# A change to a kernel

A Trainium2 kernel in Tile. Each change is traced through the code before it is run; then its result is given, and at the end why.

## The inputs

From the reference program:

~~~python
D_MODEL = 1024
BATCH = 1
SEQ = 1024
DEPTH = 2
EPS = 1e-6
ROPE_THETA = 10000.0
MASK_VALUE = -1e30
DN_HEADS = 4
DN_DK = 128
DN_DV = 128
DN_CONV = 4
DN_CHUNK = 64
SC_CHANNELS = 512
SC_CONV = 3
HG_HEADS = 4
HG_DK = 128
HG_DV = 128
HG_CHUNK = 64
SWA_PATTERNS = ((128, 1), (512, 4), (2048, 16))
SWA_HEADS = 4
SWA_DH = 128
FFN_HIDDEN = -(-8 * D_MODEL // (3 * 256)) * 256
DN_W = DN_HEADS * DN_DK
DN_VW = DN_HEADS * DN_DV
AB_SPLITS = (2 * DN_W + DN_VW, DN_VW, DN_HEADS, DN_HEADS, SC_CHANNELS, SC_CHANNELS, SC_CHANNELS)
AB_IN = sum(AB_SPLITS)
AB_OUT = DN_VW + SC_CHANNELS
HG_W = HG_HEADS * HG_DK
HG_VW = HG_HEADS * HG_DV
SWA_W = len(SWA_PATTERNS) * SWA_HEADS * SWA_DH
CD_SPLITS = (HG_W, HG_W, HG_VW, HG_VW, SWA_W, SWA_W, SWA_W)
CD_IN = sum(CD_SPLITS)
CD_OUT = HG_VW + SWA_HEADS * SWA_DH
N_EVEN = (DEPTH + 1) // 2
N_ODD = DEPTH // 2
kernel_name = 'hybrid_deltanet_shortconv_hgrn2_dilated_swa'
_drawn_inputs = setup_inputs
def setup_inputs(seed: int = 0) -> dict:
    key = jax.random.key(seed)
    keys = iter(jax.random.split(key, 24))
    f32 = jnp.float32
    def dense(shape, fan_in):
        return jax.random.normal(next(keys), shape, f32) * (fan_in ** -0.5)
    def gain(shape):
        return 1.0 + 0.02 * jax.random.normal(next(keys), shape, f32)
    x = jax.random.normal(next(keys), (BATCH, SEQ, D_MODEL), f32)
    norm_mix_g = gain((DEPTH, D_MODEL))
    norm_ffn_g = gain((DEPTH, D_MODEL))
    norm_final_g = gain((D_MODEL,))
    ab_w_in = dense((N_EVEN, D_MODEL, AB_IN), D_MODEL)
    dn_conv_w = dense((N_EVEN, DN_CONV, 2 * DN_W + DN_VW), DN_CONV)
    dn_a_log = jnp.log(jax.random.uniform(next(keys), (N_EVEN, DN_HEADS), f32, 1.0, 16.0))
    dt = jnp.exp(jax.random.uniform(next(keys), (N_EVEN, DN_HEADS), f32, math.log(1e-3), math.log(1e-1)))
    dn_dt_bias = dt + jnp.log(-jnp.expm1(-dt))
    dn_norm_g = gain((N_EVEN, DN_DV))
    sc_conv_w = dense((N_EVEN, SC_CONV, SC_CHANNELS), SC_CONV)
    ab_w_out = dense((N_EVEN, AB_OUT, D_MODEL), AB_OUT)
    cd_w_in = dense((N_ODD, D_MODEL, CD_IN), D_MODEL)
    hg_lower_bounds = 0.1 * jax.random.normal(next(keys), (N_ODD, HG_W), f32)
    hg_norm_g = gain((N_ODD, HG_DV))
    cd_w_out = dense((N_ODD, CD_OUT, D_MODEL), CD_OUT)
    ffn_w_gate = dense((DEPTH, D_MODEL, FFN_HIDDEN), D_MODEL)
    ffn_w_up = dense((DEPTH, D_MODEL, FFN_HIDDEN), D_MODEL)
    ffn_w_down = dense((DEPTH, FFN_HIDDEN, D_MODEL), FFN_HIDDEN)
    return {'x': x, 'norm_mix_g': norm_mix_g, 'norm_ffn_g': norm_ffn_g, 'norm_final_g': norm_final_g,
            'ab_w_in': ab_w_in, 'dn_conv_w': dn_conv_w, 'dn_a_log': dn_a_log, 'dn_dt_bias': dn_dt_bias,
            'dn_norm_g': dn_norm_g, 'sc_conv_w': sc_conv_w, 'ab_w_out': ab_w_out,
            'cd_w_in': cd_w_in, 'hg_lower_bounds': hg_lower_bounds, 'hg_norm_g': hg_norm_g,
            'cd_w_out': cd_w_out, 'ffn_w_gate': ffn_w_gate, 'ffn_w_up': ffn_w_up, 'ffn_w_down': ffn_w_down}
def setup_inputs(seed=0):
    import zlib
    import numpy as np
    out = dict(_drawn_inputs(seed))
    spreads = {}
    factors = {'norm_ffn_g': 3.262, 'norm_final_g': 2.998, 'dn_norm_g': 7.178, 'hg_norm_g': 8.0}
    for name, (base, spread) in spreads.items():
        noise = np.random.default_rng([zlib.crc32(name.encode()), seed]).standard_normal(out[name].shape)
        drawn = base * np.exp(spread * noise) if base else spread * noise
        out[name] = jnp.asarray(drawn.astype(out[name].dtype))
    for name, factor in factors.items():
        out[name] = (out[name] * factor).astype(out[name].dtype)
    return out
~~~

## The kernel

This version passes the check below. Parts that the changes do not touch are left out, as marked.

~~~python
from contextlib import ExitStack
import numpy as np
import concourse.bass as bass
import concourse.tile as tile
from concourse import mybir
from concourse._compat import with_exitstack
F32 = mybir.dt.float32
F32R = mybir.dt.float32r
I32 = mybir.dt.int32
AF = mybir.ActivationFunctionType
ALU = mybir.AluOpType
PSUM = bass.MemoryType.PSUM
DRAM = bass.MemoryType.DRAM
MULT, ADD, SUB, MAX, MIN = ALU.mult, ALU.add, ALU.subtract, ALU.max, ALU.min
P = 128
T_LEN = 1024
DM = 1024
KT = DM // P
NH = 2
HT = 512
# ... lines 21 to 23 left out
NF = 22
KH = KT // 2
ND = 4 * (NF // 2) * P
SB = 256
PAIRS = [(None, h) for h in range(4)] + [(p, h) for p in (1, 2, 0) for h in range(4)]
VSETS = (8, 10, 44, 46)
# ... lines 30 to 37 left out
    for layer in range(2):
        n += [("g", layer, f) for f in range(NF)] + [("u", layer, f) for f in range(NF)]
    return {k: i for i, k in enumerate(n)}
W_AT = weight_chunks()
@with_exitstack
def hybrid_trunk_kernel(ctx: ExitStack, tc: tile.TileContext, x_t, w_all, w_down, w_ba, vecs, c_f, c_i, c_rope, out):
    nc = tc.nc
    V, S, G, T = nc.vector, nc.scalar, nc.gpsimd, nc.tensor
    dma = nc.sync.dma_start
    def pool(name, side="left", space=None):
        kw = {} if space is None else {"space": space}
        if space is None:
            kw["side"] = side
        if space is not DRAM:
            kw["reuse_waits"] = "tile"
        return tc.tile_pool(name=name, bufs=1, **kw)
    hnp = ctx.enter_context(pool("hnp"))
    ring = ctx.enter_context(pool("ring", side="right"))
# ... lines 56 to 73 left out
    def psu():
        return ps.tile([P, HT], F32, tag="u", name="psu", bufs=3)
    def psm():
        return ps.tile([P, HT], F32, tag="m", name="psm", bufs=3)
    def split(hi, lo, src, eng=V):
        S.copy(hi, src)
        eng.tensor_tensor(lo, src, hi.bitcast(F32), op=SUB)
    def unit():
        return ring.tile([P, 2, DM], F32R, tag="w", name="w", bufs=4)
# ... lines 83 to 86 left out
            raw = ring.tile([P, DM], F32, tag="raw", name="raw", bufs=2)
# ... lines 88 to 94 left out
    def mm3(o, terms, first=True, last=True, late=False, **kw):
# ... lines 96 to 109 left out
    def proj(w, hn, order=range(KT), o=None, first=True, last=True, late=False):
        o = psu() if o is None else o
        mm3(o, [(w[0][:, k, :], w[1][:, k, :], hk(hn, 0, k), hk(hn, 1, k)) for k in order], first, last, late)
        return o
    def quarter(pool_=None, name="hn"):
        p, n = (hnp, 8) if pool_ is None else (pool_, 6)
        return tuple(p.tile([P, KH, HT], F32R, tag="hn", name=name + "hl"[z], bufs=n) for z in range(2))
# ... lines 117 to 119 left out
    vsum = dr.tile([4, 2, P, DM], F32, name="vsum")
    class Trunk:
# ... lines 122 to 129 left out
        def begin(self, half, src, ds=range(KT)):
# ... lines 131 to 136 left out
        def at(self, half, d):
            return self.h[half][d // KH][:, d % KH, :]
        def piece(self, half, d, eng=None, cols=ALL, n=None, alone=True):
# ... lines 140 to 153 left out
        def sums(self, half, cols=ALL, ahead=0):
# ... lines 155 to 177 left out
        def rms(self, half, cols=ALL, ahead=0):
# ... lines 179 to 198 left out
        def scale(self, half, row, pb, ks=range(KT)):
# ... lines 200 to 202 left out
        def norm(self, half, row, dg=None):
            pb = self.spread(self.rms(half) if dg is None else dg)
            hn = [quarter(), quarter()]
# ... lines 206 to 209 left out
    def splits(q, src, ks=((0, 2), (2, 4)), eng=V):
# ... lines 211 to 220 left out
    class Up:
        def __init__(self, layer, left):
# ... lines 223 to 225 left out
            self.sums_d = dr.tile([4, P, ND], F32, name=f"sd{layer}")
# ... lines 227 to 233 left out
        def raw(self, kind, f, spare=False):
            t = self.left.tile([P, DM], F32, tag="spare", name="raw", bufs=1) if spare else \
                ring.tile([P, DM], F32, tag="raw", name="raw", bufs=2)
# ... lines 237 to 242 left out
        def part(self, f, src, left, right, later=None, u=None):
# ... lines 244 to 261 left out
        def sums_late(self, a, b, s):
            G.tensor_tensor(b[:, :HT], a[:, :HT], b[:, :HT], op=SUB)
            G.tensor_tensor(a[:, HT:], a[:, HT:], s[:, :HT], op=SUB)
# ... lines 265 to 272 left out
        def prod(self, o, f, name, b, first=True, last=True, ks=range(KH), late=False):
            w = self.units[f][name]
            mm3(o, [(w[0][:, k, :], w[1][:, k, :], b[0][:, k, :], b[1][:, k, :]) for k in ks], first, last, late,
                skip_group_check=True)
        def p1(self, f, b, late=False):
            self.x[f] = psu()
            self.prod(self.x[f], f, "a11", b, late=late)
# ... lines 280 to 282 left out
        def snap(self, f):
            g = self.g1[f] = self.gate()
            S.copy(g, self.x[f])
# ... lines 286 to 294 left out
        def p5(self, f, t1, z):
            self.z[f] = z
            self.prod(z, f, "s1", t1, late=f == 2)
        def kept(self, left, name):
            if left:
                return self.scratch(name)
            return self.right.tile([P, HT], F32, tag="kr", name=name, bufs=2)
        def p6(self, f, t2):
            self.prod(self.x[f], f, "s2", t2, first=False)
            s = self.u2[f] = self.kept(f < 3, "u2")
            S.copy(s, self.x[f])
        def p7(self, f, t3):
            self.prod(self.x[f], f, "s3", t3, first=False)
        def add22(self, f):
            c = self.c22[f] = self.kept(f >= 3, "c22")
            S.copy(c, self.x[f])
            V.tensor_tensor(c, c, self.z[f], op=ADD)
        def hidden(self):
            return self.right.tile([P, HT], F32, tag="hid", name="hid", bufs=4)
        def end21(self, f, t4):
            x = self.x.pop(f)
            self.prod(x, f, "a22", t4, first=False)
            h = self.first.pop() if self.first else self.hidden()
            V.tensor_tensor(h, self.g1.pop(f), x, op=MULT)
            dma(self.hid[0, f], h)
            self.tiles[f] = [h]
        def end12(self, f, b22):
            z = self.z.pop(f)
            self.prod(z, f, "s4", b22, first=False)
            del self.units[f]
            h = self.hidden()
            V.tensor_tensor(h, self.u2.pop(f), z, op=ADD)
            S.activation(h, h, AF.Silu)
            G.tensor_tensor(h, h, self.c22.pop(f), op=MULT)
            self.late.append(lambda: dma(self.hid[1, f], h))
            self.tiles[f].append(h)
        def end(self, f, t4, b22):
            self.end21(f, t4)
            self.end12(f, b22)
            self.late.pop()()
# ... lines 335 to 340 left out
        def combine(self, f):
            g = f - NF // 2
            if g < 0:
                h0, h1 = self.tiles.pop(f)
                V.tensor_tensor(h0, h1, h0, op=SUB)
                dma(self.ts[0, f], h0)
                return
            (h0, h1), (t2, t3) = self.tiles.pop(f), self.mid.pop(f)
            V.tensor_tensor(t2, h1, t2, op=SUB)
            V.tensor_tensor(t3, h1, t3, op=SUB)
            V.tensor_tensor(h0, h0, t2, op=SUB)
# ... lines 352 to 379 stand in the diff
            self.part(f, src, left, right, todo.append, u)
            return todo[0]
        def run(self, tr, row, b11, b21, hx, close, left, right):
            E = mybir.EngineType
            with tc.manual_schedule(engines={E.PE, E.DVE, E.Activation, E.Pool}):
                b22, t3, t4 = self.turn(tr, row, b11, b21, hx, close, left, right)
            t1, t2 = self.t12
            with tc.manual_schedule(engines={E.PE, E.DVE, E.Activation, E.Pool, E.SP}):
                self.p7(2, t3)
                for f in range(3, NF - 1):
                    self.pair(f, b11, b21, b22, t1, t2, t3, t4)
                self.last_pair(b11, b21, b22, t1, t2, t3, t4, hx)
# ... lines 392 to 398 stand in the diff
            if f == 3:
                a, b, s = self.w3
                self.sums_late(a, b, s)
                self.combine(0)
                self.part_b(3, s)
# ... lines 404 to 418 left out
            if f > 3:
                self.block_load()
            s = self.sums(an, bn)
            self.end21(f - 1, t4)
# ... lines 423 to 435 stand in the diff
            self.part_c(n, bn)
            self.a = an
            self.p7(f, t3)
        def last_pair(self, b11, b21, b22, t1, t2, t3, t4, hx):
            f = NF - 1
            raws = []
            def spare():
                return self.left.tile([P, DM], F32, tag="spare", name="raw", bufs=1)
            def other():
                return self.left.tile([P, DM], F32, tag="s", name="raw", bufs=1)
            def turn():
                return ring.tile([P, DM], F32, tag="raw", name="raw", bufs=2)
# ... lines 448 to 451 left out
            def operand(p=None):
                raw, n = raws.pop(0)
                q = (p or hnp).tile([P, KH, HT], F32R, tag="hn", name="hidq", bufs=6 if p else 8)
                split(q[:, 0:n, :], q[:, 2:2 + n, :], raw)
                self.lead.append(q)
            def ask_w(raw):
                i = len(self.lead_w) * DM
                dma(raw, w_down[self.layer][0, 0][:, i:i + DM])
                self.lead_w.append(raw)
            def weight(i):
                u = unit()
                split(u[:, 0, :], u[:, 1, :], self.lead_w[i])
                self.lead_w[i] = u
            self.p1(f, b11)
            ask(0, spare())
            ask(1, other())
            self.add22(f - 1)
# ... lines 469 to 476 left out
            ask_w(spare())
            self.add11(f, g)
            self.gate11(f)
            self.end21(f - 1, t4)
# ... lines 481 to 484 left out
            self.end12(f - 1, b22)
            operand()
            ask_w(turn())
            self.late.pop()()
# ... lines 489 to 491 left out
            ask_w(spare())
# ... lines 493 to 496 left out
            self.add22(f)
# ... lines 498 to 501 left out
            x = self.bank = psu()
            for k in range(NF // 2):
                w, b = self.lead_w[k // 8], self.lead[k // 2]
                c = slice(k % 8 * P, k % 8 * P + P)
                mm3(x, [(w[:, 0, c], w[:, 1, c], b[:, k % 2, :], b[:, 2 + k % 2, :])], k == 0, k == NF // 2 - 1,
                    skip_group_check=True)
            self.end(f, t4, b22)
        def turn(self, tr, row, b11, b21, hx, close, left, right):
            def sub(eng, dst, x, y):
                eng.tensor_tensor(dst, x, y, op=SUB)
            xa = hx.tile([P, 2, DM], F32, tag="hn", name="xa", bufs=6)
            xu = hx.tile([P, 2, DM], F32R, tag="hn", name="xu", bufs=6)
            for i, kind in enumerate("gu"):
# ... lines 515 to 517 left out
            u0, g0 = (ring.tile([P, DM], F32, tag="raw", name="raw", bufs=2) for _ in range(2))
# ... lines 519 to 522 left out
            split(xu[:, 0, :], xu[:, 1, :], sa)
# ... lines 524 to 547 left out
            t1, b22 = quarter(name="t1"), quarter(name="b22")
# ... lines 549 to 629 left out
    class Local(Up):
        def __init__(self, left):
# ... lines 632 to 634 left out
            self.b12 = dr.tile([P, KH, HT], F32, name="b12")
# ... lines 636 to 677 left out
        def decay(self, f, step):
# ... lines 679 to 698 left out
            else:
                y, c = self.decays[u][1:]
                if step == 4:
                    V.tensor_tensor(c, c, y, op=SUB)
                elif step == 5:
                    S.activation(y, y, AF.Exp, scale=-1.0)
                elif step == 6:
# ... lines 706 to 713 left out
        def rope(self, f, i, half, src):
            r = (None, 4, 16)[PAIRS[f][0]]
            t = slice(half * HT, (half + 1) * HT)
            sw = self.right.tile([P, HT], F32, tag="sw", name="sw", bufs=2)
            S.copy(sw[0:64], src[64:128])
            S.copy(sw[64:128], src[0:64])
# ... lines 720 to 731 left out
        def copy22(self, f):
            c = self.c22[f] = self.right.tile([P, HT], F32, tag="c", name="c", bufs=2)
            S.copy(c, self.x[f])
        def add22(self, f):
            c = self.c22.pop(f)
            if self.turned(f):
                b = self.c22[f] = psm()
                V.tensor_tensor(b, c, self.z[f], op=ADD)
            else:
                V.tensor_tensor(c, c, self.z[f], op=ADD)
                self.silu2(f, 1, c, c)
        def rope22(self, f):
            if f in self.c22:
                self.rope(f, 1, 1, self.c22.pop(f))
            else:
                self.flush()
# ... lines 748 to 759 left out
        def end21(self, f, t4):
            self.prod(self.x[f], f, "a22", t4, first=False)
# ... lines 762 to 768 left out
        def end12(self, f, b22):
            self.prod(self.z[f], f, "s4", b22, first=False)
            del self.units[f]
# ... lines 772 to 783 left out
        def run(self, tr, row, b11, b21, hx, close, left, right):
            self.early(hx)
            E = mybir.EngineType
            engines = {E.PE, E.DVE, E.Activation, E.Pool}
            with tc.manual_schedule(engines=engines):
                b22, t3, t4 = self.turn(tr, row, b11, b21, hx, close, left, right)
            t1, t2 = self.t12
            with tc.manual_schedule(engines=engines | {E.SP}):
# ... lines 792 to 817 stand in the diff
            split(u[:, 0, :], u[:, 1, :], self.vraw[i])
            self.vu.append(u if i >= 14 else u.rearrange("p z (k e) -> p z k e", k=2))
        def rows(self, last, b11, b21, b22, t1, t2, t3, t4):
            def prod(o, i, q, j, ks=range(KH), first=False, end=False):
                t = slice(j * P, (j + 1) * P)
                mm3(o, [(q[0][:, k, t], q[1][:, k, t], self.vu[i + k // 2][:, 0, k % 2], self.vu[i + k // 2][:, 1, k % 2])
                        for k in ks], first, end, skip_group_check=True)
            def store(i, half, j, tile):
# ... lines 826 to 898 stand in the diff
                    store(3, 1, j, u2[j])
# ... lines 900 to 915 stand in the diff
            self.copy22(f - 1)
            self.decay(f - 1, 2)
            self.decay(f - 1, 3)
            if not last:
# ... lines 920 to 926 stand in the diff
            self.part_b(f, self.s)
            self.sums_late(self.a, self.b, self.s)
            self.p2(f, b21, psm())
            g = self.snap(f)
            self.rope22(f - 1)
            self.decay(f - 1, 5)
            self.decay(f, 0)
            self.end21(f - 1, t4)
# ... lines 935 to 938 left out
            self.end12(f - 1, b22)
            self.p6(f, t2)
            self.rope21(f - 1)
            self.part_d(f, self.a)
# ... lines 943 to 948 stand in the diff
            self.decay(f - 1, 7)
# ... lines 950 to 957 stand in the diff
                self.a, self.b = an, bn
            if f == 3:
                self.bounds()
            self.store()
            self.p7(f, t3)
        def early(self, hx):
            def sub(eng, dst, x, y):
                eng.tensor_tensor(dst, x, y, op=SUB)
            xa = hx.tile([P, 2, DM], F32, tag="hn", name="xa", bufs=6)
            xu = hx.tile([P, 2, DM], F32R, tag="hn", name="xu", bufs=6)
            u0, g0 = (ring.tile([P, DM], F32, tag="raw", name="raw", bufs=2) for _ in range(2))
            dma(g0, self.source("g", 0))
            for i, kind in enumerate("gu"):
# ... lines 971 to 978 left out
            split(xu[:, 0, :], xu[:, 1, :], sa)
# ... lines 980 to 986 left out
        def turn(self, tr, row, b11, b21, hx, close, left, right):
            def sub(eng, dst, x, y):
                eng.tensor_tensor(dst, x, y, op=SUB)
# ... lines 990 to 996 left out
            self.prod(y, 0, "a12", b21, last=False, ks=(0,))
            dg = tr.inverse(*parts)
            lows[1]()
            self.prod(y, 0, "a12", b21, first=False, ks=(1, 2, 3))
            pb = tr.spread(dg)
            tr.scale(1, row, pb, range(KH))
# ... lines 1003 to 1007 left out
            self.snaps = left("snaps")
            (a0, b0), (a1, b1) = tr.h[0], tr.h[1]
            lo, hi = slice(0, 2), slice(2, 4)
            t1, b22 = quarter(name="t1"), quarter(name="b22")
# ... lines 1012 to 1019 left out
            def high(t, src, cs=(lo, hi)):
                for c in cs:
                    S.copy(t[0][:, c, :], src[:, c, :])
# ... lines 1023 to 1027 left out
            s = self.left.tile([P, DM], F32, tag="s", name="ws", bufs=1)
            sub(G, s[:, HT:], ga[:, HT:], sa[:, :HT])
            dma(self.b12, a1)
# ... lines 1031 to 1034 left out
            tr.scale(1, row, pb, range(KH, KT))
# ... lines 1036 to 1045 left out
            high(b22, b1)
# ... lines 1047 to 1101 left out
    def down(layer, up, tr, hx, hr, src, step, after):
# ... lines 1103 to 1108 left out
            raw = ring.tile([P, DM], F32, tag="raw", name="raw", bufs=2)
# ... lines 1110 to 1115 left out
            q = p.tile([P, KH, HT], F32R, tag="hn", name="hidq", bufs=b)
# ... lines 1117 to 1120 left out
        def add(half, d, o, cols=ALL, done=True):
# ... lines 1122 to 1162 left out
        for n, (w_src, _, banks, new, then) in enumerate(products):
            ops[n + 1] = []
            ws = {} if n else dict(enumerate(up.lead_w))
            def at(t):
# ... lines 1167 to 1200 left out
    def out_proj(name, cat_d, tr, src, order, half, hp, ahead=None):
# ... lines 1202 to 1226 left out
        for d0, n in ((0, 4), (4, 2), (6, 2)) if layer and not half else ((0, 2), (2, 2), (4, 2), (6, 2)):
            late = d0 == 4 and w is not None
# ... lines 1229 to 1245 left out
    def mixer_ab(hn, rb, hp, tr, first, later, second, close, wba, steps):
# ... lines 1247 to 1261 left out
        def lead(o, half, carry=None):
# ... lines 1263 to 1269 left out
        sums = psm()
# ... lines 1271 to 1287 left out
        def terms(i, ks, wz, hz, first=False, last=False):
# ... lines 1289 to 1299 left out
        terms(1, ka, 0, 0, first=True)
        terms(1, ka, 0, 1)
        terms(1, ka, 1, 0)
        for ks in (kb[0:2], kb[2:4]):
# ... lines 1304 to 1309 left out
        os3.append(proj(wk(wvz, 0), hn[0], (0, 1), last=False))
        u, raw = later
# ... lines 1312 to 1314 left out
        proj(wk(wvz, 0), hn[0], (2,), os3[2], first=False, last=False)
        r = tr.inverse(*parts)
        proj(wk(wvz, 0), hn[0], (3, 4, 5), os3[2], first=False, last=False)
        pb = tr.spread(r)
        proj(wk(wvz, 0), hn[0], (6, 7), os3[2], first=False)
# ... lines 1320 to 1333 left out
        proj(wk(wqk, 1), hn[1], range(1, KT), early[1, 1], first=False)
# ... lines 1335 to 1337 left out
        with ExitStack() as es:
# ... lines 1339 to 1444 left out
            if True:
                ap_ = ea.enter_context(pool("apool", side="right"))
                def at(tag, shape=(HT,), bufs=2, p=ap_):
# ... lines 1448 to 1520 left out
                def step(u, i):
# ... lines 1522 to 1524 left out
                    elif k == "A" and waiting:
# ... lines 1526 to 1603 left out
            def delta(yd, xd, load_al, load_cx):
# ... lines 1605 to 1744 left out
                def levels(c):
                    fs = [(f, n, i % 2) for i, (f, n) in enumerate(
                        ((level4, c + 1), (level3, c + 2), (level2, c + 3), (level1, c + 4))) if 0 <= n < 8]
                    if fs:
# ... lines 1749 to 1757 left out
                        for _, g in gs:
# ... lines 1759 to 1789 left out
            work, left = small(), [0]
            def tick():
                left[0] -= 1
                if left[0] < 1:
                    left[0] = next(work, 1000)
            with tc.manual_schedule(engines={mybir.EngineType.PE}):
                left[0] = next(work)
                short_conv(tick)
                next(steps)
                for _ in work:
                    pass
    def mixer_cd(hn, hp, qkd, wv):
# ... lines 1802 to 1805 left out
        with ExitStack() as es:
# ... lines 1807 to 1810 left out
            def c4(ap):
                return ap.rearrange("p (c t) -> p c t", c=4)
            wp = es.enter_context(pool("swa", side="right"))
            attn = hl("attn", (4, P))
            G.memset(attn, 0.0)
# ... lines 1816 to 1824 stand in the diff
                    dma(z, qkd[None, h][i, :, half * HT:(half + 1) * HT])
                vt = hl("vt", (4, P), 2)
                dma(vt, scr_v[3, half * HT:(half + 1) * HT, h * P:(h + 1) * P].rearrange("(c p) d -> p c d", p=P))
                raws[h, half].append(vt)
            def hgrn(h, half, states):
# ... lines 1830 to 1834 left out
                def decayed(bs):
# ... lines 1836 to 1842 left out
                    V.tensor_tensor(mb[:, :, 1, :], bb[:, :, 1, :], ref, op=SUB)
                    if bs > 1:
                        V.tensor_tensor(mb[:, :, 0, :], ref, bb[:, :, 0, :], op=SUB)
# ... lines 1846 to 1852 left out
                def blocks(od, a, x):
                    for c in range(4):
                        for r in range(4):
                            z = slice(c * P + r * 32, c * P + (r + 1) * 32)
# ... lines 1857 to 1865 left out
                blocks(od[:, 0:P], kk, q)
                for i, m in enumerate(ms):
                    blocks(od[:, (i + 1) * P:(i + 2) * P], m, m)
# ... lines 1869 to 1875 left out
                for i in range(2):
                    blocks(od[:, i * P:(i + 1) * P], ms[i], ms[i])
# ... lines 1878 to 1890 left out
                for r in (0, 64):
                    for e in range(2):
                        S.copy(attn[r:r + 32, e::2, r + 32:r + 64],
                               od[r + e * 32:r + e * 32 + 32, 2 * P:2 * P + 64].rearrange("p (c t) -> p c t", c=2))
                for r in range(2):
                    S.copy(attn[0:64, r::2, 64:128],
                           od[r * 64:(r + 1) * 64, 3 * P:4 * P].rearrange("p (c t) -> p c t", c=2))
                for r in range(4):
                    z = slice(r * 32, (r + 1) * 32)
# ... lines 1900 to 1906 left out
                V.tensor_tensor(b3, b3[:, :, P - 1:P].to_broadcast([P, 4, P]), b3, op=SUB)
# ... lines 1908 to 1914 left out
                S.copy(kt, c4(o))
# ... lines 1916 to 1958 left out
            def hgrn_gates(tick):
                ws = [wload(("cd", 12 + 2 * i), ("cd", 13 + 2 * i)) for i in range(2)]
                for h in range(4):
                    for half in range(NH):
                        while done_c[0] <= 2 * h + half:
                            next(hg_chain, None)
                        oc = hl("oc")
                        dma(oc, scr_g[half, h])
                        xg = hl("xg", bufs=2)
# ... lines 1968 to 1974 stand in the diff
                def part(o, tt, ks):
                    t = slice(tt % 4 * P, tt % 4 * P + P)
                    mm3(o, [(hk(hn[tt // 4], 0, k)[:, t], hk(hn[tt // 4], 1, k)[:, t], v[k // 2][:, 0, k % 2],
                             v[k // 2][:, 1, k % 2]) for k in ks], ks[0] == 0, ks[-1] == KT - 1)
                def put(tt, o):
                    vs = tl("sw", bufs=2)
                    S.copy(vs, o)
# ... lines 1982 to 1991 stand in the diff
                if (h, p) == (1, 0):
                    with tc.issue_after(gate_store[0]):
                        return swa_qk_now(h, p)
                return swa_qk_now(h, p)
# ... lines 1996 to 2006 left out
            def values(h, p):
                vp = tl("vp", (8, P), 2)
                sv = scr_v[p][:, h * P:(h + 1) * P]
                if p == 0:
                    dma(vp, sv.rearrange("(j i) d -> i j d", i=P))
                elif p == 1:
                    s4 = sv.rearrange("(b i r) d -> i b r d", b=2, r=4)
                    v4 = vp.rearrange("i (r b) d -> i b r d", b=2)
                    for b in range(2):
                        dma(v4[:, b], s4[:, b])
                else:
                    s4 = sv.rearrange("(i j e) d -> e i j d", j=8, e=2)
                    for e in range(2):
                        for b in range(2):
                            r = (e + b) % 2 * 64
                            dma(vp[r:r + 64, b::2], s4[e][:, b::2])
                return vp
            class Attend:
                def __init__(self, h, p, q, k, vp):
                    self.h, self.p, self.q, self.k, self.vp = h, p, q, k, vp
# ... lines 2027 to 2029 left out
                def blocks(self, n):
                    a = 0
                    for j in (2 * n, 2 * n + 1):
                        m = self.tiles[j]
                        yield j, j % 4, m, slice(a, a + m * P)
                        a += m * P
                def scores(self, n):
# ... lines 2037 to 2039 left out
                    for j, jj, m, z in self.blocks(n):
# ... lines 2041 to 2048 left out
                    for j, jj, m, z in self.blocks(n):
# ... lines 2050 to 2054 left out
                def short_scores(self):
# ... lines 2056 to 2064 left out
                    for j in range(8):
                        z = slice(j * 64, (j + 1) * 64)
# ... lines 2067 to 2070 left out
                def short_flip(self, n):
# ... lines 2072 to 2074 left out
                    for i in range(2):
                        pt = self.pt[n + i] = diag[i]
                        copy, z = (V.tensor_copy if i else S.copy), o[:, i * P:(i + 1) * P]
                        with tc.high_priority(offset=200):
                            copy(pt[0:64, 0:256].rearrange("p (a t) -> p a t", t=64)[:, 0::3],
                                 z[0:64].rearrange("p (a t) -> p a t", t=64))
                            copy(pt[64:128, 128:192], z[64:128, 0:64])
# ... lines 2082 to 2181 left out
            late, wanted, heads = [], [], []
# ... lines 2183 to 2185 left out
            def local():
                line = [None, None]
                while True:
                    nxt = None
# ... lines 2190 to 2211 left out
            def tick(cost):
                live = done_c[0] < 8, bool(wanted or heads or busy[0])
                for i in range(2):
                    credit[i] = min(credit[i] + rate[i] * cost, 3.0 if live[i] else 1.0)
                while credit[0] >= 1 and done_c[0] < 8:
                    credit[0] -= 1
                    next(hg_chain, None)
                while credit[1] >= 1 and (wanted or heads or busy[0]):
                    credit[1] -= 1
                    next(loc)
# ... lines 2222 to 2235 left out
    mes = ExitStack()
    hp = mes.enter_context(pool("mix"))
    HALVES = slice(0, HT), slice(HT, DM)
    w0, w1 = ((unit(), ring.tile([P, DM], F32, tag="raw", name="raw", bufs=2)) for _ in range(2))
# ... lines 2240 to 2247 left out
    hn = [[quarter(), quarter()] for _ in range(NH)]
# ... lines 2249 to 2252 left out
        S.activation(hi, x, AF.Copy, scale=g)
        V.scalar_tensor_tensor(lo, x, g, hi.bitcast(F32), op0=MULT, op1=SUB)
    def second(step, ds=None, r=[]):
# ... lines 2256 to 2260 left out
        elif step == 2:
            r.append(tr.sums(1))
        elif step == 3:
            r.append(tr.inverse(*r.pop()))
        else:
            S.copy(rb[1], tr.spread(r.pop()))
    def coming(name):
        u, raw = unit(), ring.tile([P, DM], F32, tag="raw", name="raw", bufs=2)
        dma(raw, w_all[W_AT[name]])
        return u, raw
    def arrived(u, raw):
        split(u[:, 0, :], u[:, 1, :], raw)
# ... lines 2273 to 2278 left out
    ordered.enter_context(tc.manual_schedule(engines={E.PE, E.DVE, E.Activation}))
# ... lines 2280 to 2286 left out
    tr.load(0, x_t[0], range(4, KT))
    dma(cf[:, 0:P], c_f[:, 0:P])
    wraw, wba = hp.tile([P, KT, 8], F32, name="wba_raw"), hp.tile([P, KT, 32], F32, name="wba")
    dma(wraw, w_ba)
    G.memset(wba, 0.0)
    def half_arrived(w, c):
        u, raw = w
        split(u[:, 0, c], u[:, 1, c], raw[:, c])
# ... lines 2295 to 2299 left out
    first = [[w0[0], w1[0]], []]
# ... lines 2301 to 2303 left out
    ring.tile([P, 24], F32, name="pad")
# ... lines 2305 to 2307 left out
    for d in range(5, KT):
# ... lines 2309 to 2311 left out
    V.tensor_tensor(wba[:, :, 0:8], wraw, vec[:, R_MIX:R_MIX + KT, None].to_broadcast([P, KT, 8]), op=MULT)
    squares(0, range(3, KT))
    later = w1
    residual = x_t
    def finish(half, dg):
        pb = tr.spread(dg)
        for k in range(KT):
            tr.scale(half, R_FIN, pb, (k,))
            if k % 2:
                dma(out[half, k - 1:k + 1].rearrange("k p t -> p k t"), tr.h[half][k // KH][:, k % KH - 1:k % KH + 1, :])
    def gain(half, d, cols=ALL):
        h = tr.at(half, d)[:, cols]
        S.activation(h, h, AF.Copy, scale=vec[:, R_FIN + d:R_FIN + d + 1])
    def scaled(half, cols, pb, ks=((0, 2), (2, 4), (4, 6), (6, 8))):
        for a, b in ks:
            h = tr.h[half][a // KH][:, a % KH:a % KH + b - a, cols]
            V.tensor_tensor(h, h, pb[:, None, :].to_broadcast([P, b - a, pb.shape[1]]), op=MULT)
            dma(out[half, a:b, :, cols].rearrange("k p t -> p k t"), h)
    for layer in range(2):
        if layer == 0:
            ahead = [None]
            begun = out_proj("abo", cat[0][0], None, x_t[0], (4, 5, 6, 7, 0, 1, 2, 3), 0, hp, ahead)
            mixer_ab(hn, rb, hp, tr, first, later, second, es.close, wba, begun)
        else:
            with ExitStack() as fes:
                loc = Local(fes.enter_context(pool("sums")))
                b1 = hn[0]
                h1, wf = loc.run(tr, R_MIX + KT, *b1, hx, es.close, lambda n: fes.enter_context(pool(n)),
                                 lambda n: fes.enter_context(pool(n, side="right")))
            hes.close()
            mes = ExitStack()
            hp = mes.enter_context(pool("mix"))
            mixer_cd([b1, h1], hp, loc.qk, wf)
        es = ExitStack()
        tr = Trunk(es)
        row = R_FFN + layer * KT
        if layer == 0:
            ahead[0] = tr
        for half in range(NH):
# ... lines 2351 to 2356 stand in the diff
                    dg = tr.inverse(*parts)
                if half == 1 and d == 3:
                    b1 = norm_first(tr, row, dg)
        mes.close()
        hes = ExitStack()
        with ExitStack() as fes:
            hx = hes.enter_context(pool("hx"))
            up = Up(layer, fes.enter_context(pool("sums")))
            up.run(tr, row, *b1, hx, es.close, lambda n: fes.enter_context(pool(n)),
                   lambda n: fes.enter_context(pool(n, side="right")))
        es = ExitStack()
        nxt = []
        with ExitStack() as fes:
            tr = Trunk(es)
            hr = fes.enter_context(pool("hr"))
            for half in range(NH):
                tr.begin(half, None, ())
            def after(half, d, cols):
                with tc.high_priority(offset=100):
                    tr.piece(half, d, cols=cols, n=(d + half * KH) % KT, alone=half == 1)
                if layer == 0:
                    tr.save(half, d, hd[1][half])
                elif half == 1:
                    gain(half, d, cols)
            def step(q, sums=None):
                if q == 0:
                    nxt.append(tr.inverse(*sums))
                if q == 1:
                    if layer == 0:
                        nxt.append(tr.norm(0, R_MIX + KT, nxt.pop()))
                    else:
                        finish(0, nxt.pop())
            down(layer, up, tr, hx, hr, hd[2 * layer], step, after)
        hn, residual = nxt, hd[1]
    hes.close()
    es.close()
def shape_constants():
# ... lines 2394 to 2406 left out
    for n, b in enumerate(LV_SMALL):
# ... lines 2408 to 2415 left out
def laid_out(i):
    def cols(w, n):
        return w.reshape(KT, P, n, P).transpose(2, 1, 0, 3).reshape(n, P, DM)
    ab, cd = i["ab_w_in"][0], i["cd_w_in"][0]
    cd = cols(cd, 52)
    for n, m in VGROUPS:
        cd[n:n + m] = cd[n:n + m].reshape(m, P, m, KT // m, P).transpose(2, 1, 3, 0, 4).reshape(m, P, DM)
    blocks = [cols(ab[:, :2048], 16), cols(ab[:, 2056:], 12), cols(i["ab_w_out"][0], 8),
              cd, cols(i["cd_w_out"][0], 8)]
    for layer in range(2):
        blocks += [cols(i["ffn_w_gate"][layer], NF), cols(i["ffn_w_up"][layer], NF)]
    w_all = np.concatenate(blocks, axis=0)
    down = i["ffn_w_down"]
    w_down = np.ascontiguousarray(down.reshape(2, 2, NF // 2, P, 2, 4, P).transpose(0, 4, 1, 3, 5, 2, 6)).reshape(
        2, 2, 2, P, ND)
    x_t = np.ascontiguousarray(i["x"][0].reshape(NH, HT, KT, P).transpose(0, 3, 2, 1))
    w_ba = np.ascontiguousarray(ab[:, 2048:2056].reshape(KT, P, 8).transpose(1, 0, 2))
# ... lines 2433 to 2437 left out
    return [x_t, w_all, w_down, w_ba, np.ascontiguousarray(vecs)] + shape_constants()
def kernel(**inputs):
# ... lines 2440 to 2444 left out
    for i, a in enumerate(laid_out({k: np.asarray(v) for k, v in inputs.items()})):
# ... lines 2446 to 2453 left out
~~~

## The check

Each version is built for the chip and then run in the instruction-level simulator with its race detector on. The run must end, and the outputs must be finite and agree with the reference within bounds. A version can fail by a data race, a semaphore race, a deadlock, NaN or inf, wrong values, a read of memory that it has not written, or a refusal by the build. The simulator fills memory that was never written with NaN and refuses most reads of bytes that still belong to an earlier tile. Tile gives a tile its slot at its first write; tiles of one tag take their slots in the order in which the code first writes them, while other ready work may be reordered; a deadlock over slots is found when the kernel is built.

## Change 1, to the kernel above

~~~diff
--- before.py
+++ after.py
@@ -352,28 +352,20 @@
             for i, x in enumerate((t2, t3, h0)):
                 dma(self.ts[i + 1, g], x)
         def block_load(self):
-            n = self.blocks - ND // SB
-            if n < (0 if self.layer else 2 * DM // SB):
+            if self.blocks < ND // SB:
+                c = slice(self.blocks * SB, (self.blocks + 1) * SB)
                 a = self.right.tile([P, 4, SB], F32, tag="sd", name="sd", bufs=1)
-                if n < 0:
-                    c = slice(self.blocks * SB, (self.blocks + 1) * SB)
-                    dma(a, w_down[self.layer].rearrange("x y p n -> p (x y) n")[:, :, c])
-                    d = self.sums_d.rearrange("s p n -> p s n")[:, :, c]
-                else:
-                    i, c = n // (DM // SB), slice(n % (DM // SB) * SB, (n % (DM // SB) + 1) * SB)
-                    for j, at in enumerate(VSETS):
-                        dma(a[:, j], w_all[W_AT["cd", at + i]][:, c])
-                    d = vsum[:, i].rearrange("s p n -> p s n")[:, :, c]
-                self.block = d, a
+                dma(a, w_down[self.layer].rearrange("x y p n -> p (x y) n")[:, :, c])
+                self.block = c, a
                 self.blocks += 1
         def block_sums(self):
             if self.block:
-                d, a = self.block
+                c, a = self.block
                 V.tensor_tensor(a[:, 3], a[:, 2], a[:, 3], op=ADD)
                 V.tensor_tensor(a[:, 2], a[:, 0], a[:, 2], op=SUB)
                 V.tensor_tensor(a[:, 0], a[:, 3], a[:, 0], op=SUB)
                 V.tensor_tensor(a[:, 1], a[:, 1], a[:, 0], op=SUB)
-                dma(d, a)
+                dma(self.sums_d.rearrange("s p n -> p s n")[:, :, c], a)
                 self.block = None
         def prepared(self, f, src, left, right, u=None):
             todo = []
@@ -392,7 +384,6 @@
             self.combine(NF - 1)
         def pair(self, f, b11, b21, b22, t1, t2, t3, t4):
             n = f + 1
-            more = (5, 7, 9, 11) if self.layer else range(4, 16)
             self.p1(f, b11)
             self.add22(f - 1)
             an = self.raw("g", n, n % 3 == 1)
@@ -423,13 +414,13 @@
             self.part_a(n, an)
             self.sums_late(an, bn, s)
             self.end12(f - 1, b22)
-            if f in more:
+            if f in (5, 7, 9, 11):
                 self.block_sums()
             self.late.pop()()
             if f - 1 >= NF // 2:
                 self.ask(f - 1)
             self.p6(f, t2)
-            if f in more:
+            if f in (5, 7, 9, 11):
                 self.block_load()
             self.p5(f, t1, psg())
             self.part_b(n, s)
@@ -792,26 +783,18 @@
                 last = len(PAIRS) - 1
                 for f in range(3, last + 1):
                     self.pair(f, f == last, b11, b21, b22, t1, t2, t3, t4)
-                self.copy22(last)
-                self.add22(last)
-                self.end21(last, t4)
-                self.rope22(last)
-                self.v_unit()
-                self.end12(last, b22)
                 self.rows(last, b11, b21, b22, t1, t2, t3, t4)
             return [t1, b22], self.vu[14:]
+        def v_raw(self):
+            i = len(self.vraw) % 4
+            raw = ring.tile([P, DM], F32, tag="raw", name="raw", bufs=2) if i in (1, 2) else \
+                self.left.tile([P, DM], F32, tag=("spare", None, None, "s")[i], name="raw", bufs=1)
+            self.vraw.append(raw)
+            return raw
         def v_ask(self):
-            i = len(self.vraw)
-            if i < 14:
-                name, k = ("cd", 8), i % 2
-                blk = (8, 10, 0, 2, 3, 1, 46)[i // 2]
-                src = w_all[W_AT["cd", blk + k]] if blk >= 8 else vsum[blk, k]
-            elif i < 16:
-                src = w_all[W_AT["cd", 48 + i - 14]]
-            raw = self.left.tile([P, DM], F32, tag="spare", name="raw", bufs=1) if i % 3 == 0 else \
-                ring.tile([P, DM], F32, tag="raw", name="raw", bufs=2)
-            dma(raw, src)
-            self.vraw.append(raw)
+            i, k = len(self.vraw), len(self.vraw) % 2
+            blk = (8, 10, 0, 2, 3, 1, 46, 48)[i // 2]
+            dma(self.v_raw(), w_all[W_AT["cd", blk + k]] if blk >= 8 else vsum[blk, k])
         def v_unit(self):
             i = len(self.vu)
             u = unit()
@@ -826,73 +809,70 @@
                 dma(scr_v[i, half * HT + j * P:half * HT + (j + 1) * P, :], tile)
             def zt():
                 return self.right.tile([P, HT], F32, tag="z", name="z", bufs=3)
+            def nxt():
+                self.v_unit()
+                self.v_ask()
+            def back(n):
+                dma(self.v_raw().rearrange("p (k t) -> p k t", k=2), self.b12[:, 2 * n:2 * n + 2, :])
             x = [psu(), psu()]
+            self.copy22(last)
+            self.add22(last)
             for j in range(2):
                 prod(x[j], 0, b11, j, first=True)
+            self.end21(last, t4)
+            self.rope22(last)
+            self.end12(last, b22)
             self.rope21(last)
             self.add12(last)
-            self.v_ask()
-            self.v_unit()
+            nxt()
             self.rope12(last)
-            self.v_ask()
             x += [psu(), psg()]
             for j in range(2, 4):
                 prod(x[j], 0, b11, j, first=True)
-            self.v_unit()
+            nxt()
             while self.adds or self.stores:
                 self.flush()
-            self.v_ask()
             g, y = [], []
             for j in range(4):
                 y.append(psm())
                 prod(y[j], 2, b21, j, first=True, end=True)
                 g.append(zt())
                 S.copy(g[j], x[j])
-                if j > 1:
-                    self.v_unit()
-                    self.v_ask()
                 V.tensor_tensor(g[j], g[j], y[j], op=ADD)
                 store(3, 0, j, g[j])
+                if j > 1:
+                    nxt()
             u2 = []
             for n in range(2):
                 for j in range(4):
                     prod(x[j], 4, t2, j, range(2 * n, 2 * n + 2))
                 if n == 0:
-                    self.v_unit()
-                    self.v_ask()
+                    nxt()
             for j in range(4):
                 u2.append(self.scratch("u2"))
                 S.copy(u2[j], x[j])
-            self.v_unit()
-            self.v_ask()
+            nxt()
             for n in range(2):
                 for j in range(4):
                     prod(x[j], 6, t3, j, range(2 * n, 2 * n + 2))
-                self.v_unit()
-                self.v_ask()
-            def late(j):
-                c = self.right.tile([P, HT], F32, tag="c", name="c", bufs=2)
-                S.copy(c, x[j])
-                return c
+                nxt()
+                if n == 1:
+                    nxt()
             for a in (0, 2):
                 z = []
                 for j in (a, a + 1):
                     z.append(psm())
                     prod(z[-1], 8, t1, j, first=True)
-                    c = late(j)
+                    c = self.right.tile([P, HT], F32, tag="c", name="c", bufs=2)
+                    S.copy(c, x[j])
+                    if j == 0:
+                        nxt()
                     V.tensor_tensor(c, c, z[-1], op=ADD)
                     store(1, 1, j, c)
-                if a == 0:
+                if a:
+                    nxt()
                     self.v_unit()
-                    self.v_unit()
-                    self.v_ask()
-                    self.v_ask()
-                else:
-                    self.v_unit()
-                    self.v_unit()
-                    back = [ring.tile([P, DM], F32, tag="raw", name="raw", bufs=2) for _ in range(2)]
-                    for i, raw in enumerate(back):
-                        dma(raw.rearrange("p (k t) -> p k t", k=2), self.b12[:, 2 * i:2 * i + 2, :])
+                    back(0)
                 for i, j in enumerate((a, a + 1)):
                     prod(z[i], 10, b22, j, end=True)
                     V.tensor_tensor(u2[j], u2[j], z[i], op=ADD)
@@ -900,16 +880,15 @@
             for j in range(4):
                 prod(x[j], 12, t4, j, end=True)
                 if j < 2:
-                    c = slice(2 * j, 2 * j + 2)
-                    split(t1[0][:, c, :], t1[1][:, c, :], back[j].rearrange("p (k t) -> p k t", k=2))
-                if j == 1:
-                    self.v_ask()
-                    self.v_ask()
+                    self.v_unit()
+                    if j == 0:
+                        back(1)
                 c = zt()
                 S.copy(c, x[j])
                 store(1, 0, j, c)
-                if j > 1:
-                    self.v_unit()
+            for n in range(2):
+                c = slice(2 * n, 2 * n + 2)
+                split(t1[0][:, c, :], t1[1][:, c, :], self.vraw[16 + n].rearrange("p (k t) -> p k t", k=2))
         def pair(self, f, last, b11, b21, b22, t1, t2, t3, t4):
             n = f + 1
             self.p1(f, b11, True)
@@ -920,7 +899,6 @@
                 an = self.raw("g", n, n % 3 == 1)
             else:
                 self.vraw, self.vu = [], []
-                self.v_ask()
                 self.v_ask()
             self.add22(f - 1)
             self.decay(f - 1, 4)
@@ -943,6 +921,9 @@
             self.decay(f - 1, 6)
             if not last:
                 bn = self.raw("u", n, n % 3 == 2)
+            else:
+                self.v_ask()
+                self.v_ask()
             self.add12(f - 1)
             if not last:
                 self.part_a(n, an)
@@ -950,8 +931,9 @@
             self.store()
             self.p5(f, t1, psg())
             if last:
-                self.v_unit()
-                self.v_ask()
+                for _ in range(2):
+                    self.v_unit()
+                    self.v_ask()
             self.rope12(f - 1)
             if not last:
                 self.s = self.sums(an, bn)
@@ -1816,9 +1798,12 @@
             st, carry = hl("st", (3, P)), hl("carry", (P,))
             raws = {}
             def halves_of(w, half, tick):
-                o = proj(w, hn[half], range(KH), last=False)
-                tick(0.5)
-                return proj(w, hn[half], range(KH, KT), o, first=False)
+                o = psu()
+                for k in range(0, KT, 2):
+                    if k:
+                        tick(0.25)
+                    proj(w, hn[half], range(k, k + 2), o, first=k == 0, last=k == KT - 2)
+                return o
             def hgrn_fq(h, half):
                 raws[h, half] = [hl(n, bufs=2) for n in ("b", "kk", "q")]
                 for i, z in zip((2, 3, 1), raws[h, half]):
@@ -1968,7 +1953,7 @@
                         S.activation(xg, halves_of(wk(ws[h // 2], h % 2), half, tick), AF.Tanh, scale=0.5)
                         V.scalar_tensor_tensor(xg, xg, 1.0, oc, op0=ADD, op1=MULT)
                         gate_store[0] = dma(catd[half][h], xg).ins
-                        tick(0.5)
+                        tick(0.25)
             def swa_v(p, tick, w=()):
                 w = [*w, *wload(*(("cd", 40 + p * 4 + i) for i in range(len(w), 4)))]
                 v = [u.rearrange("p z (k e) -> p z k e", k=2) for u in w]
@@ -1982,10 +1967,10 @@
                     dma(scr_v[p, tt * P:(tt + 1) * P, :], vs)
                 for tts in ((0, 1, 2), (3,), (4,), (5, 6, 7)):
                     os_ = [psu() for _ in tts]
-                    for ks in ((range(0, 2), range(2, 4), range(4, 6), range(6, 8)) if len(tts) > 1 else (range(KT),)):
+                    for ks in (range(0, 2), range(2, 4), range(4, 6), range(6, 8)):
                         for tt, o in zip(tts, os_):
                             part(o, tt, ks)
-                        tick(0.75 if len(tts) > 1 else 1)
+                            tick(0.25)
                     for tt, o in zip(tts, os_):
                         put(tt, o)
             def swa_qk(h, p):
@@ -2351,6 +2336,24 @@
             steps = begun if half + layer == 0 else out_proj(("abo", "cdo")[layer], cat[layer][half], tr, residual[half],
                              ((4, 5, 6, 7, 0, 1, 2, 3), (0, 1, 2, 4, 5, 6, 3, 7))[layer], half, hp)
             for d, _ in enumerate(steps):
+                if layer + half == 0:
+                    if d in (0, 1):
+                        if d == 0:
+                            vp = mes.enter_context(pool("vsums"))
+                            sets = []
+                        sets.append([vp.tile([P, DM], F32, name=f"vs{d}{j}") for j in range(4)])
+                        for t, at in zip(sets[d], VSETS):
+                            dma(t, w_all[W_AT["cd", at + d]])
+                    if d in (2, 3, 4, 5):
+                        t = sets[d // 2 - 1]
+                        if d % 2 == 0:
+                            G.tensor_tensor(t[3], t[2], t[3], op=ADD)
+                            V.tensor_tensor(t[2], t[0], t[2], op=SUB)
+                            G.tensor_tensor(t[0], t[3], t[0], op=SUB)
+                        else:
+                            G.tensor_tensor(t[1], t[1], t[0], op=SUB)
+                            for i in range(4):
+                                dma(vsum[i, d // 2 - 1], t[i])
                 if half == 1 and d == 1:
                     parts = tr.sums(0, ahead=60)
                 if half == 1 and d == 2:
~~~

### Trace

1. Hunks in order.
   - `block_load`/`block_sums`: the vsum part goes; only `w_down` blocks into `sums_d` remain.
   - `Up.pair`: extra blocks only at f in (5, 7, 9, 11) for both layers.
   - `Local.run`: the tail `copy22 … end12` moves into `rows`.
   - `v_raw`/`v_ask`: the raw tag goes by i % 4 (spare, raw, raw, s).
   - `rows`: `nxt`/`back` replace separate calls; tags w, raw, spare, s, PSUM u and g.
   - `Local.pair`: the asks and units of the last trip move.
   - `halves_of`, `hgrn_gates`, `swa_v`: finer ticks.
   - Layer loop: eight 4 KiB tiles in a new pool `vsums`, with sums on G and V, and vsum stores.

2. Block count. ND = 4·11·128 = 5632 and ND // SB = 22. The old limit for layer 1 was `n < 0`, that is 22 blocks, with `more = (5, 7, 9, 11)`. Layer 0 now runs exactly that schedule. `self.block = c, a` is unpacked as `c, a`, and the store uses the same slice. Layer 0's `sums_d` gets the same coverage as layer 1's. Closed.

3. Who writes vsum now? At d = 0 and 1, `w_all[W_AT["cd", at + d]]` fills `sets[d]`. At d = 2, `d // 2 - 1` is 0; at d = 3 it is 0; at d = 4 and 5 it is 1. So set 0 is summed and stored at 2 and 3, and set 1 at 4 and 5. The old index was `vsum[:, i]` from `at + i`, the same mapping.

4. Sums. Old: t3 = t2+t3, t2 = t0−t2, t0 = t3−t0, t1 = t1−t0. New: the same four, with the last in the odd step. The t0 read by V (t2 = t0−t2) comes before G overwrites t0. G reads the old t2 before V overwrites it. Both crossings are tracked through the tiles, so semaphores order them. All operands are SBUF fp32, legal on GpSimd. The Trainium skill's GPSIMD page warns that consecutive Pool instructions are no barrier between cores; here each core reads only its own partitions.

5. Does the loop reach d = 5? `begun` is advanced once in `mixer_ab` by `next(steps)`. `order` names eight items, but the yields of `out_proj` are left out. If it yields per output, d goes past 5; if only per group, the second set would never be stored. The printed lines do not decide this. The half-1 code uses d up to 3 without needing more. This remains a risk.

6. Space. `vsums` adds 32 KiB on the left until `mes.close()`. Visible there: hnp 64 KiB, ring 40 KiB plus pad, and the Trunk, whose tiles are left out. The `mix` contents are left out too, so the total cannot be formed.

7. Last trip of `Local.pair`, f = 15. Raws for n = 15: 15 % 3 = 0, so a and b both lie in ring raw. Ask 0 takes spare. Asks 1 and 2 take ring raw after `part_d(f, self.a)`, where a is finished; b is changed in `sums_late`, and its `part_c` must lie in left-out lines. Ask 2 stands where bn was asked for in other trips. Ask 3 takes tag s; `self.s` was last printed in `sums_late`, earlier. Order: unit 0, ask 3, unit 1, ask 4. Ask 4 reuses spare after unit 0 has read it.

8. Can unit 1 block ACT? `sums_late` puts a difference in b[:HT] and another in a[HT:]. This fits parts a = (a11, a12), b = (s1, s2), c = (s3, a22), d = (s4), inferred since the bodies are left out. With w bufs = 4, unit 0 takes a's place, free after `p2`; unit 1 takes b's, free after `p6` and `p5`, both issued before. Unit 2 takes c's and unit 3 takes d's: the first `nxt()` in `rows` follows `end21` and `end12`. No ACT copy waits on a matmul that waits on a later ACT copy.

9. `rows` by hand.
   - `prod` 0 reads units 0 and 1, both made in the pair. Two `nxt` make units 2, 3 and asks 5, 6 (ring slots of 1, 2, consumed).
   - `prod` 2 runs with 2 and 3. At j = 2, unit 4 replaces unit 0, which `prod` 0 finished; ask 7 takes s after unit 3. At j = 3, unit 5 and ask 8 (spare after unit 4).
   - `prod` 4, n = 0 reads unit 4; unit 6 replaces 2, ask 9 replaces raw 5. n = 1 reads unit 5; then unit 7, ask 10.
   - `prod` 6, n = 0 reads unit 6; unit 8 replaces 4, ask 11. n = 1 reads 7; unit 9 replaces 5, unit 10 replaces 6, asks 12 and 13.
   - a = 0, j = 0: `prod` 8 reads 8 and 9; unit 11 replaces 7, ask 14. `prod` 10 reads 10 and 11, present.

10. a = 2: after `prod` 8 at j = 3, `nxt()` makes unit 12 over 8 and ask 15 (s, after unit 11), and unit 13 goes over 9. `back(0)` has index 16, spare, whose tenant 12 is consumed. `prod` 10 at j = 2, 3 ends units 10 and 11. `prod` 12 at j = 0 reads 12 and 13; unit 14 goes over 10; `back(1)` is index 17, ring, replacing raw 13, consumed. At j = 1, unit 15 goes over 11. The total is 16 units, and `self.vu[14:]` gives two. `vraw[16 + n]` is the pair of back loads.

11. Sources: `(8, 10, 0, 2, 3, 1, 46, 48)[i // 2]` for i = 0..15 equals the old table plus `48 + i - 14`. The `split` into t1 comes after the last `prod(…, 8, t1, …)`, and b12 was stored in `turn`.

12. PSUM. `x = [psu(), psu()]` now precedes `copy22(last)`. Tag u has 3 bufs: x15 keeps one bank, the new two take those of x13 and x14. `rope21(14)` and `rope12(14)` are issued within pair 15. The third `psu()` needs x15 free, and `rope21(last)` and `rope12(last)` stand before it. Could deferred `adds` still read x14? Their bodies are left out; `rope21` issues its copies of src directly in `S.copy(sw…)`. `psg()` comes after `add12(last)`.

13. `halves_of`: k = 0, 2, 4, 6, first at 0, last at 6: eight k-tiles. Ticks 3·0.25 + 0.25 = 1, as 0.5 + 0.5. `swa_v`: 3·4·0.25 = 3, as 4·0.75; singles 4·0.25 = 1. Ticks now fall between first writes of the three `os_`. Three u banks were already open across the old tick, so a chain step taking u would have had to wait for one of them there. Each group owns its bank, so the PSUM page's warning about two groups in one bank × quadrant is not met.

14. Weighing: indices, slots and arithmetic close. The riskiest access is the read of `vsum[blk, k]` in `v_ask`, closed by `dma(vsum[i, d // 2 - 1], t[i])` provided the loop reaches d = 5. The 32 KiB of `vsums` comes second. The forecast is a pass, with those two left-out places as the doubt.

Verdict before the run: it passes the check (chance of passing: 80 in 100).

### Result

The version passed the check.

## Why change 1 passed

A near version deadlocked:

~~~text
DeadlockException: Deadlock detected!
Tile raw_5122 (needed by I-5123, InstDMACopy from kernel.py::237) is waiting for a slot of tag 'spare' of pool 'sums' (bufs=1); all of that tag's slots are held by raw_4679.
Tile vs_4030 (needed by I-4034, InstDMACopy from kernel.py::2346) is waiting for a slot of tag 'vs' (without tag= or offset=, a tile's tag is its name) of pool 'vsums' (bufs=1); all of that tag's slots are held by vs_4029.
Tile raw_4834 (needed by I-4835, InstDMACopy from kernel.py::237) is waiting for a slot of tag 'raw' (without tag= or offset=, a tile's tag is its name) of pool 'ring' (bufs=2); all of that tag's slots are held by raw_4681, raw_4682.
[cut]
~~~

From that version to this one:

~~~diff
--- before.py
+++ after.py
@@ -2342,5 +2342,5 @@
                             vp = mes.enter_context(pool("vsums"))
                             sets = []
-                        sets.append([vp.tile([P, DM], F32, name="vs") for _ in VSETS])
+                        sets.append([vp.tile([P, DM], F32, name=f"vs{d}{j}") for j in range(4)])
                         for t, at in zip(sets[d], VSETS):
                             dma(t, w_all[W_AT["cd", at + d]])
~~~

The place most easily broken is the first write of the `vsums` tiles. `pool()` sets `bufs=1`, and the message states the rule: without `tag=` or `offset=` a tile's tag is its name. `name=f"vs{d}{j}"` gives eight names, so eight tags with one slot each. The loop over `sets[d]` can issue all four loads before any sum.

With `name="vs"` the eight tiles shared one slot. `vs_4029` took it with its load, and `vs_4030` needed it for its own load (I-4034). The first tile is released only after its last access, and its sums stand at d = 2 and 3, behind that second load: `V.tensor_tensor(t[2], t[0], t[2], op=SUB)` needs two of the tiles together. The message names this pair. Its entries on `spare` and `raw` both wait at kernel.py::237, a line of `Up.raw`, not of `v_ask`; they are likely consequences of the stuck sums, but the message does not tie them together.

The values hold because the four sums are the former ones, and `dma(vsum[i, d // 2 - 1], t[i])` fills both sets before layer 1's asks. In `rows`, each unit and raw buffer is reused only after its former tenant's last reader has been issued.

On a chip. No chip run of this version is shown, and a pass in the simulator leaves that open.

The trace in hindsight. The forecast was right. No step decided the tag question: step 1 notes "eight 4 KiB tiles in a new pool" and step 6 counts 32 KiB, but neither derives eight tags from the names under `bufs=1`, on which the near version failed. Steps 9 and 10 recount correctly: 16 units, 16 asks, two back loads.

Step 6 is false in "on the left" with "Visible there: hnp 64 KiB, ring 40 KiB plus pad": `ring` is made with `side="right"`; its 40 KiB is right.

Step 5 rested on the left-out yields of `out_proj`, step 6 on left-out `mix` tiles, step 8 on an inferred part order, step 12 on left-out rope bodies. The pass settles the space doubt, that the second set is stored, and that these orders build.

To carry over. When a change adds several tiles without `offset=` that must be live together to a pool with `bufs=1`, derive each tile's tag from its `tag=` or name and count slots per tag against the tiles first written before any is released.
